# A change to a kernel

A Trainium2 kernel in raw Bass for eight cores. Each change is traced through the code before it is run; then its result is given, and at the end why.

## The inputs

From the reference program:

~~~python
D_MODEL = 4096
BATCH = 1
SEQ = 8192
DEPTH = 1
HEAD_DIM = 128
N_Q_HEADS = D_MODEL // HEAD_DIM
N_KV_HEADS = max(N_Q_HEADS // 4, 1)
GROUP = N_Q_HEADS // N_KV_HEADS
ATTN_WIDTH = N_Q_HEADS * HEAD_DIM
KV_WIDTH = N_KV_HEADS * HEAD_DIM
WINDOW = 128
BLOCK = 128
ROPE_THETA = 500000.0
ROT_DIM = HEAD_DIM // 4
CONV_WIDTH = D_MODEL
CONV_K = 3
RMS_EPS = 1e-6
Q_END = ATTN_WIDTH
K_END = Q_END + KV_WIDTH
V_END = K_END + KV_WIDTH
AG_END = V_END + ATTN_WIDTH
CB_END = AG_END + CONV_WIDTH
CC_END = CB_END + CONV_WIDTH
CX_END = CC_END + CONV_WIDTH
CG_END = CX_END + CONV_WIDTH
MA_END = CG_END + D_MODEL
MB_END = MA_END + D_MODEL
IN_COLS = MB_END
kernel_name = "hybrid_gated_swa_shortconv_encoder"
def setup_inputs(seed: int = 0) -> dict:
    key = jax.random.key(seed)
    ks = jax.random.split(key, 12)
    f32 = jnp.float32
    x = jax.random.normal(ks[0], (BATCH, SEQ, D_MODEL), f32)
    norm_pre = 1.0 + 0.05 * jax.random.normal(ks[1], (DEPTH, D_MODEL), f32)
    w_in = jax.random.normal(ks[2], (DEPTH, D_MODEL, IN_COLS), f32) * D_MODEL ** -0.5
    b_merge = 0.1 * jax.random.normal(ks[3], (DEPTH, 2 * D_MODEL), f32)
    attn_sink = 0.5 * jax.random.normal(ks[4], (DEPTH, N_Q_HEADS), f32)
    conv_w = jax.random.normal(ks[5], (DEPTH, CONV_K, CONV_WIDTH), f32) * CONV_K ** -0.5
    conv_b = 0.05 * jax.random.normal(ks[6], (DEPTH, CONV_WIDTH), f32)
    w_attn_out = jax.random.normal(ks[7], (DEPTH, ATTN_WIDTH, D_MODEL), f32) * ATTN_WIDTH ** -0.5
    w_conv_out = jax.random.normal(ks[8], (DEPTH, CONV_WIDTH, D_MODEL), f32) * CONV_WIDTH ** -0.5
    w_out = jax.random.normal(ks[9], (DEPTH, D_MODEL, D_MODEL), f32) * D_MODEL ** -0.5
    norm_post = 1.0 + 0.05 * jax.random.normal(ks[10], (DEPTH, D_MODEL), f32)
    return {"x": x, "norm_pre": norm_pre, "w_in": w_in, "b_merge": b_merge,
            "attn_sink": attn_sink, "conv_w": conv_w, "conv_b": conv_b,
            "w_attn_out": w_attn_out, "w_conv_out": w_conv_out, "w_out": w_out,
            "norm_post": norm_post}
~~~

## The kernel

This version passes the check below. Parts that the changes do not touch are left out, as marked.

~~~python
import numpy as np
import ml_dtypes
from contextlib import ExitStack
import concourse.bass as bass
import concourse.mybir as mybir
from concourse.bass_utils import run_bass_kernel_spmd
F32 = mybir.dt.float32
BF16 = mybir.dt.bfloat16
AF = mybir.ActivationFunctionType
ALU = mybir.AluOpType
AX = mybir.AxisListType
D = 4096
S = 8192
NCORES = 8
TOK = S // NCORES
EXT = TOK + 256
KC = D // 128
HD = 128
NQH = 32
NKVH = 8
EPS = 1e-6
SCALE = HD ** -0.5
NSLOT = 4
T_Q = 0
T_K = 32
T_V = 40
T_AG = 48
# ... lines 28 to 31 left out
T_MA = 208
T_MB = 240
N_IN = 272
SB_CONST = 16512
SB_RING = SB_CONST + 6144
SB_X = SB_RING + NSLOT * 8192
SB_R = SB_X + KC * EXT * 2
SB_R2 = SB_R + KC * TOK * 2
SB_END = 229344
# ... lines 41 to 49 left out
        self.es = es
        self.esem = {e: Sem(es.enter_context(nc.semaphore("sq_" + e))) for e in COMPUTE}
        self.waited = {e: {} for e in ENGS}
        self.ops = {e: [] for e in ENGS}
    def new_sem(self, name):
        return Sem(self.es.enter_context(self.nc.semaphore(name)))
# ... lines 56 to 66 left out
    def op(self, eng, fn, waits=(), signal=True):
        w = self._waits(eng, waits)
        inc = None
        ticket = None
        if signal:
            s = self.esem[eng]
            s.count += 1
            inc = (s.h, 1)
            ticket = (s, s.count)
        self.ops[eng].append((fn, w, inc))
        return ticket
    def dma(self, eng, out, in_, dsem, waits=()):
        w = self._waits(eng, waits)
        dsem.count += 16
        self.ops[eng].append((lambda e: e.dma_start(out=out, in_=in_), w, (dsem.h, 16)))
        return (dsem, dsem.count)
    def wait_only(self, eng, waits):
        w = self._waits(eng, waits)
        if w:
            self.ops[eng].append((None, w, None))
    def done(self, *engs):
        return [(self.esem[e], self.esem[e].count) for e in engs if self.esem[e].count]
# ... lines 89 to 117 left out
        self.cx = cx
        self.slots = slots
        self.lds = {e: [cx.new_sem("wld_%s%d" % (e, i)) for i in range(len(slots))] for e in ("pool", "sp")}
        self.free = [None] * len(slots)
        self.n = 0
    def load(self, src, eng="pool", waits=()):
        i = self.n % len(self.slots)
        self.n += 1
        t = self.cx.dma(eng, self.slots[i][:], src, self.lds[eng][i], waits=[self.free[i]] + list(waits))
        return i, t
def fl(*ts):
    o = []
    for t in ts:
        if isinstance(t, list):
            o.extend(fl(*t))
        elif t is not None:
            o.append(t)
    return o
def build_nc():
    nc = bass.Bass("TRN2", target_bir_lowering=False)
    din = lambda name, shape, dt=F32: nc.dram_tensor(name, shape, dt, kind="ExternalInput").ap()
    x_ext = din("x_ext", [EXT, D])
    w_in = din("w_in", [N_IN, 128, D])
    w_a = din("w_a", [KC, 128, D])
    w_b = din("w_b", [KC, 128, D])
    w_o = din("w_o", [KC, 128, D])
    bm_d = din("bm", [128, 64])
    sink_d = din("sinkb", [128, NQH])
    convw_d = din("convw", [128, 3 * KC])
    convb_d = din("convb", [128, KC])
# ... lines 148 to 160 stand in the diff
    wo_bf = dscr("wo_bf", [KC, 128, D], BF16)
    with ExitStack() as es:
        cx = Ctx(nc, es)
        at = lambda name, shape, dt, off: nc.alloc_sbuf_tensor_at(name, shape, dt, offset=off)
        cur = [SB_CONST]
        def const(name, shape, dt):
            n = shape[1] * (4 if dt == F32 else 2)
            t = at(name, shape, dt, cur[0])
            cur[0] += (n + 31) // 32 * 32
            assert cur[0] <= SB_RING
# ... lines 171 to 183 stand in the diff
        def region(base):
            pos = [base]
            def take(name, shape, dt):
                n = (4 if dt == F32 else 2)
                for s_ in shape[1:]:
                    n *= s_
                t = at(name, shape, dt, pos[0])
                pos[0] += (n + 31) // 32 * 32
                assert pos[0] <= SB_END, name
                return t
# ... lines 194 to 207 stand in the diff
        mas = [cx.new_sem("mas%d" % i) for i in range(2)]
        wsem = cx.new_sem("wocast")
        osem = [cx.new_sem("ost%d" % i) for i in range(8)]
        xrs = [cx.new_sem("xr%d" % i) for i in range(3)]
        hT = at("hT", [128, KC, EXT], BF16, SB_X)
        OWN2 = [(128, 512), (640, 512)]
# ... lines 214 to 216 left out
        def proj(src, rhs_fn, chunks, inter=None, every=4, kc_waits=None):
            si, lt = ring.load(src)
            wt = ring.slots[si][:].rearrange("p (k c) -> p k c", c=128)
            ticket = None
            for kc in range(KC):
                for ci, (tok0, n, bi) in enumerate(chunks):
                    waits = []
                    if kc == 0:
                        waits = fl(lt, bfree[bi])
                    if kc_waits is not None and ci == 0 and kc in kc_waits:
                        waits = waits + list(kc_waits[kc])
                    lastm = kc == KC - 1 and ci == len(chunks) - 1
                    fn = (lambda e, o=banks[bi][:, 0:n], l=wt[:, kc, :], r=rhs_fn(kc, tok0, n), s=(kc == 0), p=(kc == KC - 1):
                          e.matmul(o, l, r, start=s, stop=p))
                    ticket = cx.op("pe", fn, waits=waits, signal=lastm)
                if inter is not None and kc % every == every - 1 and kc != KC - 1:
                    next(inter, None)
            ring.free[si] = ticket
            return ticket
        P = region(SB_R)
        xt = [P("xt%d" % i, [128, D], F32) for i in range(2)]
        hnb = [P("hnb%d" % i, [128, D], BF16) for i in range(2)]
        junk = P("junk0", [128, D], BF16)
# ... lines 240 to 246 stand in the diff
        hn_free = [None, None]
        bbf = [banks[i][:].bitcast(BF16) for i in range(8)]
        junk_free = None
        for t in range(10):
            b = t % 2
            lt = cx.dma("sp", xt[b][:], x_ext[t * 128:(t + 1) * 128, :], xsem[b], waits=fl(xt_free[b]))
            t_sq = cx.op("act", lambda e, b=b, t=t: e.activation(junk[:], xt[b][:], AF.Square, accum_out=st[:, t:t + 1]),
                         waits=fl(lt, junk_free))
            junk_free = t_sq
            t1 = cx.op("dve", lambda e, t=t: e.tensor_scalar(st[:, 10 + t:11 + t], st[:, t:t + 1], 1.0 / D, EPS,
                                                              ALU.mult, ALU.add), waits=[t_sq])
            t2 = cx.op("act", lambda e, t=t: e.activation(st[:, 20 + t:21 + t], st[:, 10 + t:11 + t], AF.Sqrt),
                       waits=[t1])
            t3 = cx.op("dve", lambda e, t=t: e.reciprocal(st[:, 30 + t:31 + t], st[:, 20 + t:21 + t]), waits=[t2])
            t4 = cx.op("dve", lambda e, b=b, t=t: e.scalar_tensor_tensor(
                hnb[b][:], xt[b][:], st[:, 30 + t:31 + t], gbc[:], ALU.mult, ALU.mult),
                waits=fl(t3, lt, tgb, hn_free[b]))
            xt_free[b] = [t4, t_sq]
            tp = None
            for g in range(4):
                bi = b * 4 + g
                for i in range(8):
                    kc = g * 8 + i
                    tp = cx.op("pe", lambda e, bi=bi, i=i, b=b, kc=kc: e.transpose(
                        bbf[bi][:, i * 128:(i + 1) * 128], hnb[b][:, kc * 128:(kc + 1) * 128], identb[:]),
                        waits=fl(t4, ct, bfree[bi]) if i == 0 else (), signal=(i == 7))
                src = bbf[bi][:, :].rearrange("p (k d) -> p k d", d=128)
                dst = hT[:, g * 8:(g + 1) * 8, t * 128:(t + 1) * 128]
                if g % 2 == 0:
                    ev = cx.op("act", lambda e, src=src, dst=dst: e.activation(dst, src, AF.Copy), waits=[tp])
                else:
                    ev = cx.op("dve", lambda e, src=src, dst=dst: e.tensor_copy(dst, src), waits=[tp])
# ... lines 279 to 534 stand in the diff
        for q in range(8):
            lds.append(cx.dma("sp", agT[:, q * 4:(q + 1) * 4, :], ag_sp[q * 4:(q + 1) * 4].rearrange("j p t -> p j t"),
                              ldq[q], waits=fence))
        rhs_ag = lambda kc, tok0, n: agT[:, kc, tok0:tok0 + n]
        gA_ready = [None, None]
# ... lines 540 to 542 left out
        def emit_LA(j):
            pb = pair()
            tL = proj(w_in[T_MA + j], rhs_h, [(tok0, n, pb[i]) for i, (tok0, n) in enumerate(OWN2)])
            for i in range(2):
                ea = cx.op("act", lambda e, i=i, j=j, pb=pb: e.activation(
                    gA[j % 2][:, i * 512:(i + 1) * 512], banks[pb[i]][:, :], AF.Sigmoid, bias=bm[:, j:j + 1]),
                    waits=fl(tL, gA_free[j % 2]))
                bfree[pb[i]] = [ea]
            gA_ready[j % 2] = ea
        def emit_YA(j):
# ... lines 553 to 555 left out
            for i in range(2):
                vm = cx.op("dve", lambda e, i=i, j=j, pa=pa: e.tensor_tensor(
# ... lines 558 to 571 left out
        P = region(SB_R2)
# ... lines 573 to 578 left out
        fence = cx.done("act", "dve") + ma_spill[-2:]
        cx.wait_only("act", fence)
        cx.wait_only("dve", fence)
        PA = (0, 1, 2)
# ... lines 583 to 588 left out
        for c in range(KC):
# ... lines 590 to 601 left out
            a0 = cx.op("act", lambda e, c=c: e.activation(c0t[:], u[:, 1:1025], AF.Identity, bias=convb[:, c:c + 1],
                                                          scale=convw[:, KC + c:KC + c + 1]), waits=fl(ed, c2_free))
            v1 = cx.op("dve", lambda e, c=c: e.scalar_tensor_tensor(c0t[:], u[:, 0:1024], convw[:, c:c + 1], c0t[:],
                                                                     ALU.mult, ALU.add), waits=fl(a0, ed))
            v2 = cx.op("dve", lambda e, c=c: e.scalar_tensor_tensor(c2t[:], u[:, 2:1026],
                                                                     convw[:, 2 * KC + c:2 * KC + c + 1], c0t[:],
                                                                     ALU.mult, ALU.add), waits=fl(v1, tB_free))
            u_free = v2
            tBk = proj(w_in[T_CB + c], rhs_h, [(tok0, n, PA[i]) for i, (tok0, n) in enumerate(OWN2)])
            for i in range(2):
                vb = cx.op("dve", lambda e, i=i: e.tensor_tensor(tB[:, i * 512:(i + 1) * 512], banks[PA[i]][:, :],
# ... lines 613 to 617 left out
            for i in range(2):
                eg = cx.op("act", lambda e, i=i: e.activation(sgc[:, i * 512:(i + 1) * 512], banks[PB[i]][:, :],
                                                               AF.Silu), waits=fl(tG, tB_free))
                bfree[PB[i]] = [eg]
            tB_free = cx.op("dve", lambda e, c=c: e.tensor_tensor(cbT[:, c, :], tB[:], sgc[:], ALU.mult),
                            waits=fl(eg, vb))
# ... lines 624 to 645 stand in the diff
        tYb = P("tYb", [128, TOK], F32)
        rhs_cb = lambda kc, tok0, n: cbT[:, kc, tok0:tok0 + n]
        gld_free = [cb_done, cb_done]
        mld_free = [h_done, h_done]
        tYb_free = None
        m_done = None
        for j in range(KC):
            jb = j % 2
            pa = pair()
            lg = cx.dma("sp", gld[jb][:], gb_sp[j], gbs[jb], waits=fl(gb_spill[j], gld_free[jb]))
            lm = cx.dma("sp", mld[jb][:], ma_sp[j], mas[jb], waits=fl(ma_spill[j], mld_free[jb]))
            tY = proj(w_b[j], rhs_cb, [(tok0, n, pa[i]) for i, (tok0, n) in enumerate(OWNL)],
                      kc_waits={0: [cb_done]} if j == 0 else None)
            for i in range(2):
                vm = cx.op("dve", lambda e, i=i, jb=jb, pa=pa: e.tensor_tensor(
# ... lines 661 to 670 left out
        P = region(SB_R)
# ... lines 672 to 686 left out
        for half in range(2):
            for c in range(8):
# ... lines 689 to 763 left out
                else:
# ... lines 765 to 767 left out
                    ev = [evac(t) for t in range(4)]
# ... lines 769 to 772 left out
        cx.wait_only("sp", stores)
        cx.wait_only("pool", stores)
        cx.run()
        return nc
def _tiles(w, n):
    r, c = w.shape
    return np.ascontiguousarray(w.reshape(r // 128, 128, c // n, n).transpose(2, 1, 0, 3)).reshape(c // n, 128, r // 128 * n)
# ... lines 780 to 786 stand in the diff
    bm = np.ascontiguousarray(np.asarray(b_merge, f32).reshape(64, 128).T)
    sinkb = np.ascontiguousarray(np.broadcast_to(np.asarray(attn_sink, f32).reshape(1, NQH), (128, NQH)))
    cw = np.asarray(conv_w, f32).reshape(3, KC, 128)
    convw = np.ascontiguousarray(cw.transpose(2, 0, 1).reshape(128, 3 * KC))
    convb = np.ascontiguousarray(np.asarray(conv_b, f32).reshape(KC, 128).T)
# ... lines 792 to 808 stand in the diff
    xpad[128:128 + S] = x2
    in_maps = []
    for c in range(NCORES):
        pos = (np.arange(EXT, dtype=np.int64) + c * TOK - 128)
        posf = np.clip(pos, 0, S - 1).astype(f32)
# ... lines 814 to 829 stand in the diff
    in_maps = _host_prep(x, norm_pre, w_in, b_merge, attn_sink, conv_w, conv_b, w_attn_out, w_conv_out, w_out,
                         norm_post)
    nc = build_nc()
    res = run_bass_kernel_spmd(nc, in_maps, core_ids=list(range(NCORES)))
    outs = [np.asarray(r["out"], dtype=np.float32) for r in res.results]
    return np.concatenate(outs, axis=0).reshape(1, S, D)
~~~

## The check

Each version is built for the chip and then run in the instruction-level simulator with its race detector on. The run must end, and the outputs must be finite and agree with the reference within bounds. A version can fail by a data race, a semaphore race, a deadlock, NaN or inf, wrong values, a read of memory that it has not written, or a refusal by the build. The simulator fills memory that was never written with NaN and refuses most reads of bytes that still belong to an earlier tile.

## Change 1, to the kernel above

~~~diff
--- before.py
+++ after.py
@@ -148,13 +148,12 @@
     gpost_d = din("gpost", [128, D])
     gprebc_d = din("gprebc", [128, D])
     identb_d = din("identb", [128, 128], BF16)
-    onesb_d = din("onesb", [128, 128], BF16)
-    masks_d = din("masks", [128, 4 * 128], BF16)
-    rm_d = din("rmat", [128, 128])
-    cos_d = din("cosT", [32, EXT])
-    sin_d = din("sinT", [32, EXT])
+    masks_d = din("masks", [128, 3 * 512], BF16)
+    cos_d = din("cosT", [48, EXT])
+    sin_d = din("sinT", [48, EXT])
     out_d = nc.dram_tensor("out", [TOK, D], F32, kind="ExternalOutput").ap()
     dscr = lambda name, shape, dt: nc.dram_tensor(name, shape, dt, kind="Internal").ap()
+    sg_sp = dscr("sg_sp", [KC, 128, TOK], F32)
     ag_sp = dscr("ag_sp", [KC, 128, TOK], BF16)
     ma_sp = dscr("ma_sp", [KC, 128, TOK], F32)
     gb_sp = dscr("gb_sp", [KC, 128, TOK], F32)
@@ -171,13 +170,11 @@
             return t
         bm = const("bm_s", [128, 64], F32)
         sinkb = const("sink_s", [128, NQH], F32)
-        esink = const("esink_s", [128, NQH], F32)
         convw = const("convw_s", [128, 3 * KC], F32)
         convb = const("convb_s", [128, KC], F32)
         identb = const("identb_s", [128, 128], BF16)
-        onesb = const("onesb_s", [128, 128], BF16)
-        masks = const("masks_s", [128, 512], BF16)
-        rmat = const("rmat_s", [128, 128], F32)
+        sinks = const("sinks_s", [128, NQH], F32)
+        masks = const("masks_s", [128, 3 * 512], BF16)
         ssq = const("ssq_s", [128, 64], F32)
         rso = const("rso_s", [128, 32], F32)
         st = const("st_s", [128, 40], F32)
@@ -194,14 +191,16 @@
             return take
         slots = [at("wr%d" % i, [128, D], BF16, SB_RING + i * 8192) for i in range(NSLOT)]
         ring = Ring(cx, slots)
-        banks = [es.enter_context(nc.psum_tensor("bank%d" % i, [128, 512], F32)) for i in range(8)]
+        ps = es.enter_context(nc.psum_tensor("ps", [128, 4096], F32))
+        banks = [ps[:, i * 512:(i + 1) * 512] for i in range(8)]
         bfree = [[] for _ in range(8)]
         csem = cx.new_sem("const")
         xsem = [cx.new_sem("xld%d" % i) for i in range(2)]
         gsem = cx.new_sem("gprel")
         gsem2 = cx.new_sem("gpostl")
         tsem = cx.new_sem("tabs")
-        ksem = cx.new_sem("kswap")
+        sgs = [cx.new_sem("sgs%d" % i) for i in range(2)]
+        ags = [cx.new_sem("ags%d" % i) for i in range(2)]
         ldq = [cx.new_sem("ldq%d" % i) for i in range(8)]
         spl = [cx.new_sem("spl%d" % i) for i in range(2)]
         gbs = [cx.new_sem("gbs%d" % i) for i in range(2)]
@@ -240,7 +239,7 @@
         gbc = P("gbc", [128, D], F32)
         ct = None
         for (s_t, d_t) in [(bm, bm_d), (sinkb, sink_d), (convw, convw_d), (convb, convb_d), (identb, identb_d),
-                           (onesb, onesb_d), (masks, masks_d), (rmat, rm_d)]:
+                           (masks, masks_d)]:
             ct = cx.dma("sp", s_t[:], d_t, csem)
         tgb = cx.dma("sp", gbc[:], gprebc_d, gsem)
         xt_free = [None, None]
@@ -279,256 +278,273 @@
                 bfree[bi] = [ev]
             hn_free[b] = tp
         cx.wait_only("pe", fl(bfree))
-        P = region(SB_R)
-        kT = P("kT", [128, NKVH, EXT], BF16)
-        vtok = P("vtok", [128, 10, 1024], BF16)
-        cosT = P("cosT_s", [32, EXT], F32)
-        sinS = P("sinS_s", [32, EXT], F32)
-        att_base = SB_R + 2 * 20480 + 2 * EXT * 4
-        P = region(att_base)
-        k32 = P("k32", [32, EXT], F32)
-        ksw = P("ksw", [32, EXT], F32)
-        kt1 = P("kt1", [32, EXT], F32)
-        kt2 = P("kt2", [32, EXT], F32)
-        vT_sb = [P("vTsb%d" % i, [128, EXT], BF16) for i in range(2)]
-        fence = cx.done("pe", "act", "dve")
-        tc1 = cx.dma("sp", cosT[:], cos_d, tsem, waits=fence)
-        tc2 = cx.dma("sp", sinS[:], sin_d, tsem, waits=fence)
-        cx.wait_only("act", cx.done("dve"))
-        cx.wait_only("dve", cx.done("act"))
-        sets = [(0, 1, 2), (3, 4, 5)]
-        CH3 = [(0, 512), (512, 512), (1024, 256)]
-        pending = None
-        k_post = None
-        vsb_free = [None, None]
-        for ti in range(16):
-            isk = ti < 8
-            g = ti % 8
-            bs = sets[ti % 2]
-            tk = proj(w_in[(T_K if isk else T_V) + g], rhs_h, [(tok0, n, bs[i]) for i, (tok0, n) in enumerate(CH3)])
-            if pending is not None:
-                pending()
-                pending = None
-            if isk:
-                for i, (tok0, n) in enumerate(CH3):
-                    ea = cx.op("act", lambda e, g=g, i=i, tok0=tok0, n=n, bs=bs: e.activation(
-                        kT[:, g, tok0:tok0 + n], banks[bs[i]][:, 0:n], AF.Copy), waits=[tk])
-                    ed = cx.op("act", lambda e, i=i, tok0=tok0, n=n, bs=bs: e.activation(
-                        k32[0:32, tok0:tok0 + n], banks[bs[i]][0:32, 0:n], AF.Copy), waits=fl(tk, k_post))
-                    bfree[bs[i]] = [ed]
-                d1 = cx.dma("sp", ksw[0:16, :], k32[16:32, :], ksem, waits=fl(ed, k_post))
-                d2 = cx.dma("sp", ksw[16:32, :], k32[0:16, :], ksem, waits=fl(ed, k_post))
-                o1 = cx.op("dve", lambda e: e.tensor_tensor(kt1[:], k32[:], cosT[:], ALU.mult),
-                           waits=fl(ed, tc1, tc2, k_post))
-                o2 = cx.op("dve", lambda e: e.tensor_tensor(kt2[:], ksw[:], sinS[:], ALU.mult),
-                           waits=fl(d1, d2, tc2, k_post))
-                k_post = cx.op("dve", lambda e, g=g: e.tensor_tensor(kT[0:32, g, :], kt1[:], kt2[:], ALU.add),
-                               waits=[o1, o2, ea])
-            else:
-                vb = ti % 2
-                for i, (tok0, n) in enumerate(CH3):
-                    ea = cx.op("act", lambda e, vb=vb, i=i, tok0=tok0, n=n, bs=bs: e.activation(
-                        vT_sb[vb][:, tok0:tok0 + n], banks[bs[i]][:, 0:n], AF.Copy), waits=fl(tk, vsb_free[vb]))
-                    bfree[bs[i]] = [ea]
-                def post(g=g, vb=vb, ea=ea):
-                    for t in range(10):
-                        bi = 6 + t // 5
-                        tpt = cx.op("pe", lambda e, bi=bi, t=t, vb=vb: e.transpose(
-                            bbf[bi][:, (t % 5) * 128:(t % 5 + 1) * 128], vT_sb[vb][:, t * 128:(t + 1) * 128], identb[:]),
-                            waits=fl(ea, bfree[bi]) if t % 5 == 0 else (), signal=(t % 5 == 4))
-                        if t % 5 == 4:
-                            c1 = cx.op("dve", lambda e, g=g, bi=bi, t=t: e.tensor_copy(
-                                vtok[:, t - 4:t + 1, g * 128:(g + 1) * 128],
-                                bbf[bi][:, 0:640].rearrange("p (t d) -> p t d", d=128)), waits=[tpt])
-                            bfree[bi] = [c1]
-                    vsb_free[vb] = tpt
-                pending = post
-        pending()
-        P = region(att_base)
-        qT = [P("qT%d" % i, [128, TOK], BF16) for i in range(2)]
-        q32 = P("q32", [128, TOK], F32)
-        qsw = P("qsw", [32, TOK], F32)
-        sg = [P("sg%d" % i, [128, TOK], F32) for i in range(2)]
-        pT = [P("pT%d" % i, [128, 384], BF16) for i in range(3)]
-        sgt = P("sgt", [128, TOK], F32)
-        rden = P("rden", [128, 512], F32)
-        agf = P("agf", [128, 512], F32)
-        agout = [P("agout%d" % i, [128, TOK], BF16) for i in range(2)]
-        cx.wait_only("act", cx.done("dve", "pe"))
-        cx.wait_only("dve", cx.done("act", "pe"))
-        t_es = cx.op("act", lambda e: e.activation(esink[:], sinkb[:], AF.Exp), waits=[ct])
-        A = (0, 1)
-        B = (2, 3)
-        A_free = fl(bfree[0], bfree[1])
-        B_free = fl(bfree[2], bfree[3])
-        q_ready = [None, None]
-        q_free = [None, None]
-        sg_ready = [None, None]
-        sg_free = [None, None]
-        sgt_free = None
-        rot_free = None
-        s_free = [fl(bfree[4]), fl(bfree[5])]
-        pT_free = [None, None, None]
-        acc_free = fl(bfree[6], bfree[7])
-        ag_free = [None, None]
-        cnt = {"s": 0, "p": 0}
-        ag_spill = []
-        rden_free = None
-        agf_free = None
-        def attention(h):
-            nonlocal acc_free, rden_free, agf_free
-            g = h // 4
-            hb = h % 2
-            last_s = None
-            for hf in range(2):
-                tiles = list(range(4 * hf, 4 * hf + 6))
-                info = {}
-                def emit_S(t):
-                    nonlocal last_s
-                    n_lo = max(t - 2, 4 * hf)
-                    n_hi = min(t, 4 * hf + 3)
-                    N = (n_hi - n_lo + 1) * 128
-                    si = cnt["s"] % 2
-                    cnt["s"] += 1
-                    pi = cnt["p"] % 3
-                    cnt["p"] += 1
-                    sb_ = banks[4 + si]
-                    mlist = []
-                    for n in range(n_lo, n_hi + 1):
-                        mi = None
-                        if n == t:
-                            mi = 0 if t == 0 else 1
-                        elif n == t - 2:
-                            mi = 3 if t == 9 else 2
-                        if mi is not None:
-                            mlist.append(((n - n_lo) * 128, mi))
-                    ts = cx.op("pe", lambda e, sb_=sb_, t=t, n_lo=n_lo, N=N: e.matmul(
-                        sb_[:, 0:N], kT[:, g, t * 128:(t + 1) * 128], qT[hb][:, n_lo * 128:n_lo * 128 + N],
-                        start=True, stop=True), waits=fl(q_ready[hb], s_free[si]), signal=(len(mlist) == 0))
-                    for k_, (off, mi) in enumerate(mlist):
-                        lastm = (k_ == len(mlist) - 1)
-                        ts = cx.op("pe", lambda e, sb_=sb_, off=off, mi=mi: e.matmul(
-                            sb_[:, off:off + 128], identb[:], masks[:, mi * 128:(mi + 1) * 128],
-                            start=False, stop=True, skip_group_check=True), signal=lastm)
-                    last_s = ts
-                    te = cx.op("act", lambda e, sb_=sb_, pi=pi, N=N: e.activation(
-                        pT[pi][:, 0:N], sb_[:, 0:N], AF.Exp, scale=SCALE), waits=fl(ts, pT_free[pi], t_es))
-                    s_free[si] = [te]
-                    info[t] = (pi, n_lo, N, te)
-                def emit_PV(t):
-                    pi, n_lo, N, te = info[t]
-                    c0 = (n_lo - 4 * hf) * 128
-                    first = (t == tiles[0])
-                    cx.op("pe", lambda e, t=t, pi=pi, c0=c0, N=N, first=first: e.matmul(
-                        banks[6][:, c0:c0 + N], vtok[:, t, g * 128:(g + 1) * 128], pT[pi][:, 0:N],
-                        start=first, stop=True, skip_group_check=True),
-                        waits=fl(te, acc_free if first else None), signal=False)
-                    td = cx.op("pe", lambda e, pi=pi, c0=c0, N=N, first=first: e.matmul(
-                        banks[7][:, c0:c0 + N], onesb[:], pT[pi][:, 0:N],
-                        start=first, stop=True, skip_group_check=True), signal=True)
-                    pT_free[pi] = td
-                    return td
-                emit_S(tiles[0])
-                yield
-                td = None
-                for i, t in enumerate(tiles):
-                    if i + 1 < len(tiles):
-                        emit_S(tiles[i + 1])
-                    td = emit_PV(t)
-                    yield
-                e1 = cx.op("act", lambda e, h=h: e.activation(rden[:], banks[7][:], AF.Ln, bias=esink[:, h:h + 1]),
-                           waits=fl(td, t_es, rden_free))
-                e2 = cx.op("act", lambda e: e.activation(rden[:], rden[:], AF.Exp, scale=-1.0), waits=[e1])
-                e3 = cx.op("dve", lambda e: e.tensor_tensor(agf[:], banks[6][:], rden[:], ALU.mult),
-                           waits=fl(e2, td, agf_free))
-                e4 = cx.op("dve", lambda e, hf=hf, hb=hb: e.tensor_tensor(
-                    agout[hb][:, hf * 512:(hf + 1) * 512], agf[:], sg[hb][:, hf * 512:(hf + 1) * 512],
-                    ALU.mult), waits=fl(e3, sg_ready[hb], ag_free[hb]))
-                acc_free = [e3, e1]
-                rden_free = e3
-                agf_free = e4
-            q_free[hb] = last_s
-            sg_free[hb] = e4
-            dsp = cx.dma("sp", ag_sp[h], agout[hb][:], spl[hb], waits=[e4])
-            ag_free[hb] = dsp
-            ag_spill.append(dsp)
-        for h in range(NQH + 1):
-            gen = attention(h - 1) if h >= 1 else None
-            if h < NQH:
-                hb = h % 2
-                bfree[0] = bfree[1] = fl(A_free)
-                tq = proj(w_in[T_Q + h], rhs_h, [(tok0, n, A[i]) for i, (tok0, n) in enumerate(OWN2)], inter=gen)
-                for i in range(2):
-                    ea = cx.op("act", lambda e, hb=hb, i=i: e.activation(
-                        qT[hb][:, i * 512:(i + 1) * 512], banks[A[i]][:, :], AF.Copy), waits=fl(tq, q_free[hb]))
-                    ed = cx.op("act", lambda e, i=i: e.activation(
-                        q32[:, i * 512:(i + 1) * 512], banks[A[i]][:, :], AF.Copy), waits=fl(tq, rot_free))
-                def rot_hook(hb=hb, ea=ea, ed=ed):
-                    nonlocal A_free, rot_free
-                    for i in range(2):
-                        tr = cx.op("pe", lambda e, i=i: e.matmul(
-                            banks[A[i]][:, :], rmat[:], q32[:, i * 512:(i + 1) * 512], start=True, stop=True),
-                            waits=fl(ea, ed, ct), signal=(i == 1))
-                    for i in range(2):
-                        ev = cx.op("act", lambda e, i=i: e.activation(
-                            qsw[:, i * 512:(i + 1) * 512], banks[A[i]][0:32, :], AF.Copy), waits=fl(tr, rot_free))
-                    o1 = cx.op("dve", lambda e: e.tensor_tensor(q32[0:32, :], q32[0:32, :], cosT[:, 128:128 + TOK],
-                                                                ALU.mult), waits=fl(tr, ed, rot_free))
-                    o2 = cx.op("dve", lambda e: e.tensor_tensor(qsw[:], qsw[:], sinS[:, 128:128 + TOK], ALU.mult),
-                               waits=fl(ev, rot_free))
-                    o3 = cx.op("dve", lambda e, hb=hb: e.tensor_tensor(qT[hb][0:32, :], q32[0:32, :], qsw[:], ALU.add),
-                               waits=fl(o1, o2, ea, q_free[hb]))
-                    rot_free = o3
-                    A_free = [ea, ed, ev]
-                    q_ready[hb] = [o3, ea]
-                A_free = [ea, ed]
-                q_ready[hb] = None
-                def g_inter(gen=gen, hook=rot_hook):
-                    step = 0
-                    fin = gen is None
-                    while True:
-                        if step == 1:
-                            hook()
-                        if not fin:
-                            try:
-                                next(gen)
-                            except StopIteration:
-                                fin = True
-                        step += 1
-                        yield
-                bfree[2] = bfree[3] = fl(B_free)
-                tg = proj(w_in[T_AG + h], rhs_h, [(tok0, n, B[i]) for i, (tok0, n) in enumerate(OWN2)],
-                          inter=g_inter())
-                for i in range(2):
-                    a1 = cx.op("act", lambda e, i=i: e.activation(
-                        sgt[:, i * 512:(i + 1) * 512], banks[B[i]][:, :], AF.Exp, scale=-1.0), waits=fl(tg, sgt_free))
-                    a2 = cx.op("act", lambda e, i=i: e.activation(
-                        sgt[:, i * 512:(i + 1) * 512], sgt[:, i * 512:(i + 1) * 512], AF.Ln, bias=1.0), waits=[a1])
-                    ea = cx.op("act", lambda e, i=i: e.activation(
-                        sgt[:, i * 512:(i + 1) * 512], sgt[:, i * 512:(i + 1) * 512], AF.Exp, scale=-1.0), waits=[a2])
-                    eb = cx.op("dve", lambda e, hb=hb, i=i: e.tensor_tensor(
-                        sg[hb][:, i * 512:(i + 1) * 512], banks[B[i]][:, :], sgt[:, i * 512:(i + 1) * 512],
-                        ALU.mult), waits=fl(ea, sg_free[hb]))
-                sgt_free = eb
-                B_free = [ea, eb]
-                sg_ready[hb] = eb
-            if gen is not None:
-                for _ in gen:
-                    pass
-        bfree[0] = bfree[1] = fl(A_free)
-        bfree[2] = bfree[3] = fl(B_free)
-        bfree[4], bfree[5] = s_free
-        bfree[6] = bfree[7] = fl(acc_free)
         np_ = [0]
         def pair():
             p = PAIRS[np_[0] % 4]
             np_[0] += 1
             return p
+        sgst = [at("sgst%d" % i, [128, TOK], F32, SB_END - 8224 + i * 4096) for i in range(2)]
+        sgst_free = [None, None]
+        sg_spill = []
+        for h in range(NQH):
+            pb = pair()
+            tg = proj(w_in[T_AG + h], rhs_h, [(tok0, n, pb[i]) for i, (tok0, n) in enumerate(OWN2)])
+            for i in range(2):
+                ea = cx.op("act", lambda e, h=h, i=i, pb=pb: e.activation(
+                    sgst[h % 2][:, i * 512:(i + 1) * 512], banks[pb[i]][:, :], AF.Silu), waits=fl(tg, sgst_free[h % 2]))
+                bfree[pb[i]] = [ea]
+            sgst_free[h % 2] = cx.dma("sp", sg_sp[h], sgst[h % 2][:], spl[h % 2], waits=[ea])
+            sg_spill.append(sgst_free[h % 2])
+        P = region(SB_R)
+        cosT = P("cosT_s", [48, EXT], F32)
+        sinT = P("sinT_s", [48, EXT], F32)
+        kT = [P("kT%d" % i, [128, EXT], BF16) for i in range(2)]
+        vtok = [P("vtok%d" % i, [128, 10, 128], BF16) for i in range(2)]
+        qT = [P("qT%d" % i, [128, 4, TOK], BF16) for i in range(2)]
+        rt = P("rt", [48, TOK], F32)
+        rsw = P("rsw", [48, TOK], F32)
+        pr = [P("pr%d" % i, [128, 385], F32) for i in range(4)]
+        pb16 = [P("pb%d" % i, [128, 384], BF16) for i in range(6)]
+        pT = [P("pT%d" % i, [128, 768], BF16) for i in range(2)]
+        sgl = [P("sgl%d" % i, [128, 4, 512], F32) for i in range(2)]
+        ago = [P("ago%d" % i, [128, 4, 512], BF16) for i in range(2)]
+        nm = P("nm", [128, 8], F32)
+        den = P("den", [128, 8], F32)
+        rden = P("rden", [128, 8], F32)
+        fence = cx.done("pe", "act", "dve") + sg_spill[-2:]
+        tc1 = cx.dma("sp", cosT[:], cos_d, tsem, waits=fence)
+        tc2 = cx.dma("sp", sinT[:], sin_d, tsem, waits=fence)
+        cx.wait_only("act", fence)
+        cx.wait_only("dve", fence)
+        t_sk = cx.op("dve", lambda e: e.tensor_scalar(sinks[:], sinkb[:], 1.0 / SCALE, None, ALU.mult), waits=[ct])
+        s2 = ps[:, 4 * 512:6 * 512].rearrange("p (b n) -> p b n", n=512)
+        sS = [None, None]
+        t_rz = cx.op("dve", lambda e: e.memset(rsw[0:32, :], 0.0))
+        k_free = [None, None]
+        v_free = [None, None]
+        q_free = [None, None]
+        k_ready = [None, None]
+        v_ready = [None, None]
+        q_ready = [None, None]
+        rot_free = t_rz
+        pr_free = [None] * 4
+        pb_free = [None] * 6
+        pT_free = [None, None]
+        sgl_free = [None, None]
+        sgl_ready = [None, None]
+        ago_free = [None, None]
+        ag_spill = []
+        def rotary(psrc, n, off, tab, dst, waits):
+            nonlocal rot_free
+            v = rt[:, off:off + n]
+            w1 = rsw[:, off:off + n]
+            cs, sn = tab(cosT), tab(sinT)
+            sh = (lambda a: a.rearrange("p (a b) -> p a b", b=128)) if len(psrc.shape) == 3 else (lambda a: a)
+            o1 = cx.op("dve", lambda e: e.tensor_tensor(sh(w1)[0:16], psrc[32:48], sn[32:48], ALU.mult),
+                       waits=fl(waits, rot_free, tc1, tc2))
+            o2 = cx.op("dve", lambda e: e.tensor_tensor(sh(w1)[32:48], psrc[0:16], sn[0:16], ALU.mult),
+                       waits=fl(waits, rot_free))
+            o3 = cx.op("dve", lambda e: e.tensor_tensor(sh(v), psrc[0:48], cs[0:48], ALU.mult),
+                       waits=fl(waits, rot_free))
+            o4 = cx.op("dve", lambda e: e.tensor_tensor(dst, sh(v), sh(w1), ALU.add), waits=[o1, o2, o3])
+            rot_free = o4
+            return o3, o4
+        ext_mid = lambda t: t[:, 128:128 + TOK]
+        halo = lambda t: t.rearrange("p (a b) -> p a b", b=128)[:, 0::9, :]
+        def unit_S(u):
+            g, n, hp = u // 16, (u % 16) // 2, u % 2
+            gb = g % 2
+            if u % 16 == 0:
+                sS[0] = cx.op("dve", lambda e, g=g: e.tensor_copy(
+                    s2[:, :, 385:386], sinks[:, 4 * g:4 * g + 2].rearrange("p (a b) -> p a b", b=1)),
+                    waits=fl(bfree[4], bfree[5], t_sk))
+                sS[1] = cx.op("dve", lambda e, g=g: e.tensor_copy(
+                    s2[:, :, 0:1], sinks[:, 4 * g + 2:4 * g + 4].rearrange("p (a b) -> p a b", b=1)),
+                    waits=fl(bfree[4], bfree[5], t_sk))
+            if n % 4 == 0 and hp == 0:
+                th = n // 4
+                sgl_ready[th] = cx.dma("sp", sgl[th][:], sg_sp[4 * g:4 * g + 4, :, th * 512:(th + 1) * 512]
+                                       .rearrange("h p t -> p h t"), sgs[th], waits=fl(sgl_free[th], sg_spill[-2:], t_rz))
+            for i in range(2):
+                hl = hp * 2 + i
+                ts = cx.op("pe", lambda e, i=i, hl=hl, n=n, gb=gb: e.matmul(
+                    banks[4 + i][:, 1:385], qT[gb][:, hl, n * 128:(n + 1) * 128], kT[gb][:, n * 128:n * 128 + 384],
+                    start=True, stop=True), waits=fl(k_ready[gb], q_ready[gb], bfree[4 + i], sS))
+            if u % 16 == 15:
+                k_free[gb] = ts
+                q_free[gb] = ts
+            mi = 0 if n == 0 else (2 if n == 7 else 1)
+            uc = (u % 4) * 2
+            lo = 1 - hp
+            edges = s2[:, :, 1:385].rearrange("p b (k n) -> p b k n", n=128)[:, :, 0::2, :]
+            m1 = cx.op("dve", lambda e, mi=mi: e.tensor_tensor(
+                edges, edges, masks[:, mi * 512:(mi + 1) * 512].rearrange("p (b k n) -> p b k n", b=2, k=2), ALU.add),
+                waits=[ts])
+            m2 = cx.op("dve", lambda e, lo=lo, uc=uc: e.reduce_max(nm[:, uc:uc + 2], s2[:, :, lo:lo + 385], AX.X, negate=True),
+                       waits=[m1])
+            m3 = cx.op("dve", lambda e, uc=uc: e.tensor_scalar(nm[:, uc:uc + 2], nm[:, uc:uc + 2], SCALE, None, ALU.mult),
+                       waits=[m2])
+            te = []
+            for i in range(2):
+                hl = hp * 2 + i
+                te.append(cx.op("act", lambda e, i=i, hl=hl, uc=uc, lo=lo: e.activation(
+                    pr[hl][:], banks[4 + i][:, lo:lo + 385], AF.Exp, bias=nm[:, uc + i:uc + i + 1], scale=SCALE,
+                    accum_out=den[:, uc + i:uc + i + 1]), waits=fl(m3, pr_free[hl])))
+                bfree[4 + i] = [te[i]]
+            rd = cx.op("dve", lambda e, uc=uc: e.reciprocal(rden[:, uc:uc + 2], den[:, uc:uc + 2]), waits=fl(te))
+            for i in range(2):
+                hl = hp * 2 + i
+                bi = (u % 3) * 2 + i
+                sc = cx.op("act", lambda e, i=i, hl=hl, bi=bi, uc=uc, hp=hp: e.activation(
+                    pb16[bi][:], pr[hl][:, hp:hp + 384], AF.Copy, scale=rden[:, uc + i:uc + i + 1]),
+                    waits=fl(rd, te[i], pb_free[bi]))
+                pr_free[hl] = sc
+            p_ready[u] = sc
+        def unit_T(u):
+            for k in range(3):
+                for i in range(2):
+                    bi = (u % 3) * 2 + i
+                    tt = cx.op("pe", lambda e, k=k, i=i, bi=bi: e.transpose(
+                        bbf[6][:, k * 256 + i * 128:k * 256 + (i + 1) * 128], pb16[bi][:, k * 128:(k + 1) * 128],
+                        identb[:]), waits=fl(p_ready[u], bfree[6]) if k + i == 0 else (), signal=(k == 2 and i == 1))
+            pb_free[(u % 3) * 2] = pb_free[(u % 3) * 2 + 1] = tt
+            ev = cx.op("act", lambda e, b=u % 2: e.activation(pT[b][:], bbf[6][:, 0:768], AF.Copy),
+                       waits=fl(tt, pT_free[u % 2]))
+            bfree[6] = [ev]
+            pT_ready[u] = ev
+        def unit_V(u):
+            g, n, hp = u // 16, (u % 16) // 2, u % 2
+            gb = g % 2
+            c0 = hp * 256
+            for k in range(3):
+                tv = cx.op("pe", lambda e, k=k, n=n, gb=gb, c0=c0, b=u % 2: e.matmul(
+                    banks[7][:, c0:c0 + 256], vtok[gb][:, n + k, :], pT[b][:, k * 256:(k + 1) * 256],
+                    start=(k == 0), stop=(k == 2)),
+                    waits=fl(v_ready[gb], pT_ready[u], bfree[7]) if k == 0 else (), signal=(k == 2))
+            pT_free[u % 2] = tv
+            if u % 16 == 15:
+                v_free[gb] = tv
+            th, nn = n // 4, n % 4
+            av = cx.op("dve", lambda e, hp=hp, th=th, nn=nn, c0=c0: e.tensor_tensor(
+                ago[th][:, hp * 2:hp * 2 + 2, nn * 128:(nn + 1) * 128],
+                banks[7][:, c0:c0 + 256].rearrange("p (a b) -> p a b", b=128),
+                sgl[th][:, hp * 2:hp * 2 + 2, nn * 128:(nn + 1) * 128], ALU.mult),
+                waits=fl(tv, sgl_ready[th], ago_free[th]))
+            bfree[7] = [av]
+            if nn == 3 and hp == 1:
+                sgl_free[th] = av
+                ago_free[th] = cx.dma("sp", ag_sp[4 * g:4 * g + 4, :, th * 512:(th + 1) * 512].rearrange("h p t -> p h t"),
+                                      ago[th][:], ags[th], waits=[av])
+                ag_spill.append(ago_free[th])
+        p_ready = {}
+        pT_ready = {}
+        def attention():
+            for s in range(18 * NKVH + 8):
+                for fn, back in ((unit_S, 0), (unit_T, 2), (unit_V, 3)):
+                    g, r = divmod(s - back, 18)
+                    if s >= back and r < 16 and g < NKVH:
+                        fn(g * 16 + r)
+                yield
+        gen = None
+        def slot():
+            if gen is not None:
+                next(gen, None)
+        def hooked(src, chunks, bks):
+            si, lt = ring.load(src)
+            wt = ring.slots[si][:].rearrange("p (k c) -> p k c", c=128)
+            for kc in range(KC):
+                for ci, ((tok0, n), bi) in enumerate(zip(chunks, bks)):
+                    fn = (lambda e, o=banks[bi][:, 0:n], l=wt[:, kc, :], r=rhs_h(kc, tok0, n), s=(kc == 0), p=(kc == KC - 1):
+                          e.matmul(o, l, r, start=s, stop=p))
+                    t = cx.op("pe", fn, waits=fl(lt, bfree[bi]) if kc == 0 else (),
+                              signal=(kc == KC - 1 and ci == len(chunks) - 1))
+                if kc % 8 == 7 and kc != KC - 1:
+                    slot()
+            ring.free[si] = t
+            return t, wt, si
+        def keys(g):
+            gb = g % 2
+            t, wt, si = hooked(w_in[T_K + g], OWN2, (0, 1))
+            hx = hT[:].rearrange("p k (a b) -> p k a b", b=128)
+            for kc in range(KC):
+                th = cx.op("pe", lambda e, kc=kc: e.matmul(
+                    banks[3][:, 0:256].rearrange("p (a b) -> p a b", b=128), wt[:, kc, :], hx[:, kc, 0::9, :],
+                    start=(kc == 0), stop=(kc == KC - 1)), waits=fl(bfree[3]) if kc == 0 else (), signal=(kc == KC - 1))
+            ring.free[si] = th
+            for i in range(2):
+                ea = cx.op("act", lambda e, gb=gb, i=i: e.activation(
+                    kT[gb][:, 128 + i * 512:128 + (i + 1) * 512], banks[i][:], AF.Copy), waits=fl(t, k_free[gb]))
+            for i in range(2):
+                o3, o4 = rotary(banks[i][:], 512, i * 512, lambda tb, i=i: tb[:, 128 + i * 512:128 + (i + 1) * 512],
+                                kT[gb][0:48, 128 + i * 512:128 + (i + 1) * 512], fl(t, ea, k_free[gb]))
+                bfree[i] = [o3, ea]
+            p3 = banks[3][:, 0:256].rearrange("p (a b) -> p a b", b=128)
+            ea = cx.op("act", lambda e, gb=gb: e.activation(halo(kT[gb][:]), p3, AF.Copy), waits=fl(th, k_free[gb]))
+            o3, o4 = rotary(p3, 256, 0, lambda tb: halo(tb[:]), halo(kT[gb][:])[0:48], fl(th, ea, k_free[gb]))
+            bfree[3] = [o3, ea]
+            k_ready[gb] = [o4, ea]
+        def values(g):
+            gb = g % 2
+            si, lt = ring.load(w_in[T_V + g])
+            wt = ring.slots[si][:].rearrange("p (k c) -> p k c", c=128)
+            for t in range(10):
+                bi = (2, 3, 2)[t // 4]
+                col = (t % 4) * 128
+                for kc in range(KC):
+                    tv = cx.op("pe", lambda e, bi=bi, col=col, kc=kc, t=t: e.matmul(
+                        banks[bi][:, col:col + 128], hT[:, kc, t * 128:(t + 1) * 128], wt[:, kc, :],
+                        start=(kc == 0), stop=(kc == KC - 1)),
+                        waits=fl(lt, bfree[bi]) if kc == 0 and t % 4 == 0 else (), signal=(kc == KC - 1))
+                if t % 4 == 3 or t == 9:
+                    n = t % 4 + 1
+                    ev = cx.op("act", lambda e, gb=gb, bi=bi, t=t, n=n: e.activation(
+                        vtok[gb][:, t - n + 1:t + 1, :], banks[bi][:, 0:n * 128].rearrange("p (a b) -> p a b", b=128),
+                        AF.Copy), waits=fl(tv, v_free[gb]))
+                    bfree[bi] = [ev]
+                if t in (2, 5, 8):
+                    slot()
+            ring.free[si] = tv
+            v_ready[gb] = [ev]
+        def queries(g):
+            gb = g % 2
+            for hl in range(4):
+                bks = ((0, 1), (2, 3))[hl % 2]
+                t, _, _ = hooked(w_in[T_Q + 4 * g + hl], OWN2, bks)
+                for i in range(2):
+                    ea = cx.op("act", lambda e, gb=gb, hl=hl, i=i, b=bks[i]: e.activation(
+                        qT[gb][:, hl, i * 512:(i + 1) * 512], banks[b][:], AF.Copy), waits=fl(t, q_free[gb]))
+                for i in range(2):
+                    o3, o4 = rotary(banks[bks[i]][:], 512, i * 512, lambda tb, i=i: tb[:, 128 + i * 512:128 + (i + 1) * 512],
+                                    qT[gb][0:48, hl, i * 512:(i + 1) * 512], fl(t, ea, q_free[gb]))
+                    bfree[bks[i]] = [o3, ea]
+            q_ready[gb] = [o4, ea]
+        gst = [at("gst%d" % i, [128, TOK], F32, SB_END - 8224 + i * 4096) for i in range(2)]
+        gst_free = fl(sg_spill[-1])
+        gst_free = [gst_free, gst_free]
+        gb_spill = []
+        def emit_LB(j, bks, task):
+            tL = task(j, bks)
+            for i in range(2):
+                ea = cx.op("act", lambda e, i=i, j=j, b=bks[i]: e.activation(
+                    gst[j % 2][:, i * 512:(i + 1) * 512], banks[b][:, :], AF.Sigmoid, bias=bm[:, 32 + j:33 + j]),
+                    waits=fl(tL, gst_free[j % 2]))
+                bfree[bks[i]] = [ea]
+            gst_free[j % 2] = cx.dma("sp", gb_sp[j], gst[j % 2][:], spl[j % 2], waits=[ea])
+            gb_spill.append(gst_free[j % 2])
+        for g in range(NKVH):
+            keys(g)
+            values(g)
+            queries(g)
+            if g == 0:
+                gen = attention()
+        NFILL = 10
+        for j in range(NFILL):
+            emit_LB(j, ((0, 1), (2, 3))[j % 2], lambda j, bks: hooked(w_in[T_MB + j], OWN2, bks)[0])
         P = region(SB_R)
         agT = P("agT", [128, KC, TOK], BF16)
         gA = [P("gA%d" % i, [128, TOK], F32) for i in range(2)]
         mst = [P("mst%d" % i, [128, TOK], F32) for i in range(2)]
-        fence = cx.done("pe", "act", "dve") + ag_spill[-2:]
+        fence = cx.done("pe", "act", "dve") + ag_spill[-2:] + gb_spill[-2:] + sgl_ready
         cx.wait_only("act", fence)
         cx.wait_only("dve", fence)
         lds = []
@@ -624,22 +640,16 @@
             wo_cast = cx.dma("pool", wo_bf[c], w_o[c], wsem)
         cb_done = tB_free
         P = region(SB_R2)
-        gst = [P("gst%d" % i, [128, TOK], F32) for i in range(2)]
+        gst = [P("gst%db" % i, [128, TOK], F32) for i in range(2)]
         gld = [P("gld%d" % i, [128, TOK], F32) for i in range(2)]
-        cx.wait_only("act", cx.done("dve"))
-        gst_free = [None, None]
-        gb_spill = []
-        for j in range(KC):
-            pb = pair()
-            tL = proj(w_in[T_MB + j], rhs_h, [(tok0, n, pb[i]) for i, (tok0, n) in enumerate(OWN2)])
-            for i in range(2):
-                ea = cx.op("act", lambda e, i=i, j=j, pb=pb: e.activation(
-                    gst[j % 2][:, i * 512:(i + 1) * 512], banks[pb[i]][:, :], AF.Sigmoid, bias=bm[:, 32 + j:33 + j]),
-                    waits=fl(tL, gst_free[j % 2]))
-                bfree[pb[i]] = [ea]
-            gst_free[j % 2] = cx.dma("sp", gb_sp[j], gst[j % 2][:], spl[j % 2], waits=[ea])
-            gb_spill.append(gst_free[j % 2])
-        h_done = tL
+        cx.wait_only("act", cx.done("dve") + sgl_ready)
+        def task_LB(j, bks):
+            nonlocal h_done
+            h_done = proj(w_in[T_MB + j], rhs_h, [(tok0, n, bks[i]) for i, (tok0, n) in enumerate(OWN2)])
+            return h_done
+        h_done = None
+        for j in range(NFILL, KC):
+            emit_LB(j, pair(), task_LB)
         P = region(SB_X)
         mT = [P("mT%d" % i, [128, KC, 512], BF16) for i in range(2)]
         mld = [P("mld%d" % i, [128, TOK], F32) for i in range(2)]
@@ -780,7 +790,10 @@
 def _host_prep(x, norm_pre, w_in, b_merge, attn_sink, conv_w, conv_b, w_attn_out, w_conv_out, w_out, norm_post):
     f32 = np.float32
     x2 = np.asarray(x, f32).reshape(S, D)
-    w_in2 = _tiles(np.asarray(w_in, f32).reshape(D, -1), 128)
+    cols = np.arange(N_IN * 128)
+    hd = cols[:T_V * 128].reshape(-1, 128)
+    cols[:T_V * 128] = hd[:, np.concatenate([np.arange(16), np.arange(32, 48), np.arange(16, 32), np.arange(48, 128)])].ravel()
+    w_in2 = _tiles(np.asarray(w_in, f32).reshape(D, -1)[:, cols], 128)
     w_a2 = _tiles(np.asarray(w_attn_out, f32).reshape(D, D), 128)
     w_b2 = _tiles(np.asarray(w_conv_out, f32).reshape(D, D), 128)
     w_o2 = np.ascontiguousarray(np.asarray(w_out, f32).reshape(4, 8, 128, 8, 512).transpose(3, 0, 2, 1, 4)).reshape(KC, 128, D)
@@ -792,17 +805,10 @@
     gpost = np.ascontiguousarray(np.broadcast_to(np.asarray(norm_post, f32).reshape(1, D), (128, D)))
     gprebc = np.ascontiguousarray(np.broadcast_to(np.asarray(norm_pre, f32).reshape(1, D), (128, D)))
     identb = np.eye(128, dtype=f32).astype(ml_dtypes.bfloat16)
-    onesb = np.ones((128, 128), dtype=f32).astype(ml_dtypes.bfloat16)
-    jj = np.arange(128)[:, None]
-    ii = np.arange(128)[None, :]
-    NEG = np.float32(-30000.0)
-    mL = np.where(jj >= ii, np.float32(0.0), NEG).astype(f32)
-    mR = np.where(jj <= ii, np.float32(0.0), NEG).astype(f32)
-    full = np.full((128, 128), NEG, f32)
-    rmat = np.zeros((128, 128), f32)
-    for p in range(16):
-        rmat[p + 16, p] = 1.0
-        rmat[p, p + 16] = 1.0
+    qi = np.arange(128)[:, None]
+    kj = np.arange(384)[None, :]
+    band = (kj >= qi) & (kj <= qi + 256)
+    NEG = np.float32(-1e30)
     rot = 32
     inv_freq = (np.float32(500000.0) ** (-np.arange(0, rot, 2, dtype=f32) / np.float32(rot))).astype(f32)
     xpad = np.zeros((S + 256, D), f32)
@@ -814,16 +820,20 @@
         ang = (posf[:, None] * inv_freq[None, :]).astype(f32)
         cosv = np.cos(ang).astype(f32).T
         sinv = np.sin(ang).astype(f32).T
-        cosT = np.ascontiguousarray(np.concatenate([cosv, cosv], axis=0))
-        sinS = np.ascontiguousarray(np.concatenate([-sinv, sinv], axis=0))
-        masks = np.concatenate([full if c == 0 else mL, mL, mR, full if c == NCORES - 1 else mR], axis=1)
+        one = np.ones_like(cosv)
+        cosT = np.ascontiguousarray(np.concatenate([cosv, one, cosv], axis=0))
+        sinT = np.ascontiguousarray(np.concatenate([sinv, 0 * one, -sinv], axis=0))
+        lo = band & ((kj >= 128) | (c > 0))
+        hi = band & ((kj < 256) | (c < NCORES - 1))
+        edge = [np.where(m, np.float32(0.0), NEG).reshape(128, 1, 3, 128)[:, :, 0::2] for m in (lo, band, hi)]
+        masks = np.concatenate([np.broadcast_to(m, (128, 2, 2, 128)).reshape(128, 512) for m in edge], axis=1)
         in_maps.append({
             "x_ext": np.ascontiguousarray(xpad[c * TOK:c * TOK + EXT]),
             "w_in": w_in2, "w_a": w_a2, "w_b": w_b2, "w_o": w_o2,
             "bm": bm, "sinkb": sinkb, "convw": convw, "convb": convb, "gpost": gpost, "gprebc": gprebc,
-            "identb": identb, "onesb": onesb,
+            "identb": identb,
             "masks": np.ascontiguousarray(masks).astype(ml_dtypes.bfloat16),
-            "cosT": cosT, "sinT": sinS, "rmat": rmat,
+            "cosT": cosT, "sinT": sinT,
         })
     return in_maps
 def kernel(x, norm_pre, w_in, b_merge, attn_sink, conv_w, conv_b, w_attn_out, w_conv_out, w_out, norm_post):
~~~

### Trace

1. Hunks in the diff's order.
- Inputs: `onesb`, `rmat` go; `masks` [128,1536] BF16, `cosT`/`sinT` [48,1280]; scratch `sg_sp`.
- Constants: `esink`, `onesb`, `rmat` go; `sinks` comes, `masks` grows.
- PSUM: one tensor `ps`, `banks[i]` are slices of it; `ksem` goes, `sgs`, `ags` come.
- Constant load list shortened.
- Attention rewritten: gate pre-pass through `sgst`, then `keys`/`values`/`queries` on banks 0-3, `unit_S` on 4 and 5, `unit_T` on 6, `unit_V` on 7, woven in by `slot()`; ten `emit_LB` fillers; longer fence before `agT`.
- Gate-b phase: `gst` bound again at SB_R2, `emit_LB` called for j = 10..31.
- Host: rotary columns permuted, new masks and tables.

2. Space. Constants: 256+128+384+128+256+128+3072+256+128+160 = 4896 of 6144. SB_X = 55424, SB_R = 137344, SB_R2 = 202880. Attention region, offsets from SB_R: tables 10240, `kT` to 15360, `vtok` to 20480, `qT` to 36864, `rt` and `rsw` to 45056, `pr` (4 × 1568) to 51328, `pb16` to 55936, `pT` to 59008, `sgl0` to 67200, `sgl1` to 75392, `ago` to 83584, small ones to 83680. The end is 221024. `sgst`/`gst` start at SB_END − 8224 = 221120 and end at 229312. It fits, with 96 bytes between them.

3. Gate pre-pass. `sgst` lies above the pre-norm buffers (73728 bytes from SB_R, ending at 211072). ACT waits on `sgst_free[h % 2]`, and the DMA waits on `[ea]`, so one transfer per `spl` semaphore is in flight at a time. `sg_spill[-2:]` holds the final counts of both `spl` semaphores; the first `sgl` loads wait on these and on `t_rz`, which follows the DVE fence. Closed.

4. Rotary. The host order is 0-15, 32-47, 16-31, 48-127, so the pair sits on partitions 0-15 and 32-47. `o1` reads PSUM and SBUF both from partition 32 and writes at 0; `o2` is the reverse. Only `o4` has two SBUF inputs, both from partition 0, so the Trainium skill's different-quadrant hang on VectorE does not arise. `rsw` rows 16-31 are zeroed by `t_rz`. The signs: w1[0:16] = x2·(−sin), w1[32:48] = x1·sin. Right. ACT's copy precedes the DVE reads of the same bank through `ea` in `waits`, so no bank collision.

5. Slots. `hooked` gives 3 (kc 7, 15, 23), `values` 3 (t 2, 5, 8), so a group gives 3+3+12 = 18. The generator starts after g = 0, so groups 1-7 give 126 steps and the fillers 30: 156 against 152 steps. `unit_S` of group g runs at s = 18g..18g+15, inside group g+1's projections, so `k_free` and `q_free` are set before `keys(g+2)`. `unit_V`'s last is at 18g+18, the first slot of `keys(g+2)`, before `values(g+2)` reads `v_free`. Every wait names an earlier traced ticket, so no cycle.

6. Scores. Matmul writes columns 1:385. With hp = 0 the window is 1..385, sink at 385; with hp = 1 it is 0..384, sink at 0. The sink columns are DVE-written before the first matmul (`sS`) and matmuls never touch them. `edges` has steps 512, 256, 1: three free dimensions. The Trainium skill gives `s3s3d3_tt` three 3-D patterns, and the step pair 512/256 even merges. Only one input is PSUM. `nm`, `den`, `rden` rotate over four units, ordered by the ts→m1→m3→te→rd→sc chain. `pb16` over three units: T(u−3) is traced at step u−1, before S(u). Closed.

7. PV. Bank 7 waits on `bfree[7]`, `pT` on V(u−2), traced at step u+1 before T(u) at u+2. `ago` and `sgl` per half: the load at 18g+8·th follows the free at 18(g−1)+8·th+10. Closed.

8. Fillers. `emit_LB` has `lambda e, i=i, j=j, b=bks[i]: e.activation(gst[j % 2][:, ...` . Which `gst` does the lambda see? `op` only does `self.ops[eng].append((fn, w, inc))`, and the lists are played at `cx.run()`, the last step of `build_nc`. `gst` is not a default argument; it is a free variable of `build_nc`. Before `cx.run()` the line `gst = [P("gst%db" % i, [128, TOK], F32) for i in range(2)]` binds it anew. So the activations of all 32 `emit_LB` calls, the ten fillers included, write `gst0b`/`gst1b` at SB_R2. The DMA argument `gst[j % 2][:]` is evaluated when `emit_LB` is called, so the fillers' DMAs read the old buffers at 221120.

9. Consequence of step 8. SB_R2 is offset 65536 from SB_R. `gst0b` covers 65536-69632: the tail of `sgl0` (65536-67200) and the head of `sgl1`. `gst1b` covers 69632-73728, inside `sgl1`. The 126 earlier steps end group 6's scores, so group 7 begins at s = 126, in filler 0. Its `sgl0` load is issued there (SP, waits `sgl_free[0]`, `sg_spill`, `t_rz`); its `sgl1` load at s = 134, the last slot of filler 2.

10. Is filler 0's ACT write ordered with that `sgl0` load? Its waits are `fl(tL, gst_free[0])`: a PE ticket and an old spill. Steps 126-128 put no `av` of group 7 before it (the first V is at s = 129), and only `av` waits on `sgl_ready`. Nothing orders the load's DMA write with ACT's write of 65536-67200; later `av` reads of head 3 in `sgl0` are unordered with some of these writes too. Filler 2's write of `gst0b` against the `sgl1` load of s = 134 is the same. Had `gst` stayed at 221120, these would not overlap; they do.

11. Values, besides. On a chip `gb_sp[0..9]` would receive the old bytes at 221120, the SiLU gates of heads 30 and 31, instead of sigmoids: wrong, but finite. The host permutation covers columns below `T_V * 128` only, so V is unaffected; masks close the padding at the first and last core. No fault there.

12. Weighing. The late binding of `gst` is certain. It gives an ACT write against an `sgl` DMA with no ordering, met while the run is still in the fillers, and, on a chip, wrong gate values. The race detector meets the first. The forecast is a data race in SBUF between the filler activations and the `sgl` loads or their readers, with wrong values behind it.

Verdict before the run: it fails with a data race (chance of passing: 4 in 100).

### Result

The version failed with a data race.

~~~text
RaceCondition: Single-core race (core 0)
WRITE(gst0b_109) without proper synchronization with prior op WRITE(sgl0_88) that updates sgs0 to 128, but this WRITE only waited on sgs0 >= 112. The prior op is SDMA packets on HWDGE queue of SP (qSPDynamicHW) engines 0,1,2,3,4,5,6,7,8,9,10,11,12,13,14,15 (#78 on engine 0).
Prior Instruction I-38001 :  SP DMACopy out=[dt.float32@sgl0_88_set:[[2048, 128], [512, 4], [1, 512]]] in=[dt.float32@sg_sp_set+3670016:[[1024, 128], [131072, 4], [1, 512]]] queue=qSPDynamicHW mode=Copy oob_is_err=True cce_op=AluOpType.bypass single_packet=False ant_dge_precooked=True  update:S[sgs0]+=16
Current Instruction I-32926 : ACT Activation out=[dt.float32@gst0b_109_set:[[1024, 128], [1, 512]]] in=[dt.float32@ps_set:[[4096, 128], [1, 512]], dt.float32@bm_s_43_set+32:[[64, 128], [1, 1]], 1, 0] func=ActivationFunctionType.Sigmoid  update:S[sq_act]++1
~~~

## Trying a fix

Steps 8 to 10 already found this. The ACT write `gst0b_109` with bias offset 32 is filler 0; the prior SP write `sgl0_88` is group 7's load, bringing `sgs0` to 128, while ACT had waited only for 112. The lambda must fix its `gst` buffer when `emit_LB` is called.

~~~diff
--- before.py
+++ after.py
@@ -526,6 +526,6 @@
             tL = task(j, bks)
             for i in range(2):
-                ea = cx.op("act", lambda e, i=i, j=j, b=bks[i]: e.activation(
-                    gst[j % 2][:, i * 512:(i + 1) * 512], banks[b][:, :], AF.Sigmoid, bias=bm[:, 32 + j:33 + j]),
+                ea = cx.op("act", lambda e, i=i, j=j, b=bks[i], gt=gst[j % 2]: e.activation(
+                    gt[:, i * 512:(i + 1) * 512], banks[b][:, :], AF.Sigmoid, bias=bm[:, 32 + j:33 + j]),
                     waits=fl(tL, gst_free[j % 2]))
                 bfree[bks[i]] = [ea]
~~~

Fillers 0 to 9 now write 221120 to 229312, above the attention region's end at 221024, and their DMAs read those same tiles. ACT's earlier fence on both last `sg_spill` tickets frees the bytes. Calls for j = 10 to 31 bind the SB_R2 pair. No count or space changes. The risk left is a second fault in the attention, in its values or in left-out lines that reuse a name; it looks small. Chance of passing: 86 in 100.

The patched version passed the check.

The pass confirms that fixing the buffer at call time clears the reported race, and the output compare now holds; the patched version was not run on a chip. It cures the fault: for the fillers, activation and DMA share one buffer. It adds no wait and gives up no overlap and no part of the change. No other place to mend is seen in the printed code.

## Why change 1 failed

A name that is free in a stored lambda takes the value it has when `cx.run()` plays the list, while an argument evaluated at the `cx.dma` call keeps the value of that moment. Before the change these lines were safe: one gate-b loop followed the one printed binding of `gst`, so both readings met the same buffers.

A chip would be harmed. By the code, `gb_sp[0]` to `gb_sp[9]` get stale gate bytes on every schedule, and the Trainium skill takes DMA data as landed only at the full semaphore count. Not run on a chip.

The trace in hindsight. The forecast was right, and by the true cause. Step 8 decided it, with steps 9 and 10 naming the very pair in the message: filler 0's write of `gst0b` against the `sgl0` load at step 126. One clause of step 10 is false as written: "only `av` waits on `sgl_ready`". The failing version also adds `sgl_ready` to the fence before `agT` and to ACT's wait before the gate-b phase. Both come after the fillers, so the conclusion of step 10 stands.

Recounted: the attention region ends at 221024; group 7 starts at 7 × 18 = 126; the first V of that group is at 129; the overlap is 65536 to 67200.

The result settles that nothing orders filler 0 with that load. The stale `gb_sp` values of step 11 follow from the code but were not reported by this run; the patched version does not have them. Steps 2 to 7 are consistent with its pass, since it keeps the lines they weigh.

To carry over. When a builder stores lambdas and plays them at the end, check each name in a lambda body that is not a default argument for a later rebinding in the enclosing function, above all when a helper is called both before and after a buffer is re-placed under the same name.
